# A change to a kernel

A Trainium2 kernel in raw Bass. Each change is traced through the code before it is run; then its result is given, and at the end why.

## The inputs

From the reference program:

~~~python
D_MODEL = 1024
BATCH = 1
SEQ = 512
DEPTH = 2
GRID_W = 64
CTX_LEN = 256
N_MIXERS = 4
KIND_POOL = 0
KIND_CONV = 1
KIND_MLA = 2
KIND_DIFF = 3
ATTN_KINDS = (KIND_MLA, KIND_DIFF)
Q_BLOCK = 128
ROPE_BASE = 10000.0
NORM_EPS = 1e-6
D_FF = 4 * D_MODEL
POOL_WINDOWS = (2, 4, 8, 16)
POOL_GROUP = D_MODEL // len(POOL_WINDOWS)
CONV_WIDTH = 3
MLA_HEADS = D_MODEL // 128
MLA_NOPE = 128
MLA_ROPE = 64
MLA_V = 128
MLA_Q_LORA = 3 * D_MODEL // 8
MLA_KV_LORA = D_MODEL // 4
MLA_SCALE = (MLA_NOPE + MLA_ROPE) ** -0.5
DIFF_HEADS = D_MODEL // 128
DIFF_HEAD_DIM = D_MODEL // (2 * DIFF_HEADS)
DIFF_SCALE = DIFF_HEAD_DIM ** -0.5
kernel_name = "hybrid_interleaved_diffusion_trunk"
_drawn_inputs = setup_inputs
def setup_inputs(seed: int = 0) -> dict:
    key = jax.random.key(seed)
    k = jax.random.split(key, 24)
    def nrm(i, shape, scale):
        return jax.random.normal(k[i], shape, jnp.float32) * scale
    n_pool = len(range(KIND_POOL, DEPTH, N_MIXERS))
    n_conv = len(range(KIND_CONV, DEPTH, N_MIXERS))
    n_mla = len(range(KIND_MLA, DEPTH, N_MIXERS))
    n_diff = len(range(KIND_DIFF, DEPTH, N_MIXERS))
    D = D_MODEL
    return dict(
        x=nrm(0, (BATCH, SEQ, D), 1.0),
        c=nrm(1, (BATCH, D), 1.0),
        ctx=nrm(2, (BATCH, CTX_LEN, D), 1.0),
        c_ctx=nrm(3, (D,), 1.0),
        ada_w=nrm(4, (DEPTH, D, 6 * D), 0.5 * D ** -0.5),
        ada_b=nrm(5, (DEPTH, 6 * D), 0.02),
        norm_g=1.0 + nrm(6, (DEPTH, 4, D), 0.05),
        ffn_w1=nrm(7, (DEPTH, D, D_FF), D ** -0.5),
        ffn_w2=nrm(8, (DEPTH, D_FF, D), D_FF ** -0.5),
        pool_w=nrm(9, (n_pool, len(POOL_WINDOWS), POOL_GROUP, POOL_GROUP), POOL_GROUP ** -0.5),
        pool_scale=1.0 + nrm(10, (n_pool, D), 0.1),
        conv_in_w=nrm(11, (n_conv, D, 3 * D), D ** -0.5),
        conv_w=nrm(12, (n_conv, CONV_WIDTH, D), CONV_WIDTH ** -0.5),
        conv_out_w=nrm(13, (n_conv, D, D), D ** -0.5),
        mla_w_down=nrm(14, (n_mla, D, MLA_Q_LORA + MLA_KV_LORA + MLA_ROPE), D ** -0.5),
        mla_g_q=1.0 + nrm(15, (n_mla, MLA_Q_LORA), 0.05),
        mla_g_kv=1.0 + nrm(16, (n_mla, MLA_KV_LORA), 0.05),
        mla_w_uq=nrm(17, (n_mla, MLA_Q_LORA, MLA_HEADS * (MLA_NOPE + MLA_ROPE)), MLA_Q_LORA ** -0.5),
        mla_w_ukv=nrm(18, (n_mla, MLA_KV_LORA, MLA_HEADS * (MLA_NOPE + MLA_V)), MLA_KV_LORA ** -0.5),
        mla_w_o=nrm(19, (n_mla, MLA_HEADS * MLA_V, D), (MLA_HEADS * MLA_V) ** -0.5),
        diff_w_qkv=nrm(20, (n_diff, D, 3 * D), D ** -0.5),
        diff_lambda=nrm(21, (n_diff, 4, DIFF_HEAD_DIM), 0.1),
        diff_g_subln=1.0 + nrm(22, (n_diff, 2 * DIFF_HEAD_DIM), 0.05),
        diff_w_o=nrm(23, (n_diff, D, D), D ** -0.5),
    )
def setup_inputs(seed=0):
    import zlib
    import numpy as np
    out = dict(_drawn_inputs(seed))
    spreads = {}
    factors = {}
    for name, (base, spread) in spreads.items():
        noise = np.random.default_rng([zlib.crc32(name.encode()), seed]).standard_normal(out[name].shape)
        drawn = base * np.exp(spread * noise) if base else spread * noise
        out[name] = __import__('jax').numpy.asarray(drawn.astype(out[name].dtype))
    for name, factor in factors.items():
        out[name] = (out[name] * factor).astype(out[name].dtype)
    return out
~~~

## The kernel

This version passes the check below. Parts that the changes do not touch are left out, as marked.

~~~python
from contextlib import ExitStack
import concourse.bass as bass
from concourse import mybir
F32 = mybir.dt.float32
F32R = mybir.dt.float32r
ALU = mybir.AluOpType
ACT = mybir.ActivationFunctionType
P = 128
D = 1024
NC = D // P
T = 512
NT = T // P
FF = 4096
EPS = 1e-6
WINDOWS = (2, 4, 8, 16)
GROUP = D // len(WINDOWS)
UK, UN = 4, 512
BANKS = UN // P
QUARTERS = 4
QF = FF // QUARTERS
Q_UNITS = 8
POOL_U = 0
FFN_U = (1, 1 + 4 * Q_UNITS + 16)
CONV_U = 1 + 4 * Q_UNITS
OUT_U = CONV_U + 12
UNITS = FFN_U[1] + 4 * Q_UNITS
RAW_SLOTS = 2
CV_GROUPS = (0, 1, 3, 4)
CV_COLS = (0, 256, 128, 384)
SHIFT_M, SCALE_M, GATE_M, SHIFT_F, SCALE_F, GATE_F = range(6)
FIRST_SEGS = (SCALE_M, SHIFT_M, GATE_M, SCALE_F, SHIFT_F)
LATER_SEGS = 7
ADA_SLOTS = 3
ADA_FIRST = len(FIRST_SEGS) * NC
ADA_DVE = 3 * NC
ADA_Q = 2 * LATER_SEGS
LOOP_Q = QUARTERS - 1
LAST_STEPS = (3, 3, 3, 3, 2, 0, 0, 0)
ADA_ORDER = (*range(2 * NC), *range(ADA_DVE, ADA_DVE + 4), *range(2 * NC, ADA_DVE), *range(ADA_DVE + 4, ADA_FIRST))
Y_SLOTS = 2
ORDER_SLOTS = (0, 1, 2, 5, 6) + tuple(i % 5 if i < 4 * NC else i % 3 for i in range(5, ADA_FIRST))
FIRST_SLOTS = tuple(ORDER_SLOTS[ADA_ORDER.index(a)] for a in range(ADA_FIRST))
V_ADA_B = 0
V_NORM_G = 2 * 6 * NC
V_POOL = V_NORM_G + 2 * 4 * NC
V_CONV = V_POOL + NC
V_C = V_CONV + 3 * NC
V_END = V_C + NC
R_BANK, R2_BANK, Y_BANK, XV_BANK = 6, 5, (0, 7, 7, 7), (1, 4, 4)
ADA_STEPS = (4, 4, 4, 6, 7, 8, 10, 12, 16)
ROW_BANKS = (6, 3)
def trunk(nc, x, c, ada_w, ada_b, norm_g, ffn_w1, ffn_w2, pool_w, pool_scale, conv_in_w, conv_w, conv_out_w, out):
    with ExitStack() as ctx:
        def sb(name, shape, dt=F32):
            return ctx.enter_context(nc.sbuf_tensor(name, shape, dt))
        def sem(name):
            return ctx.enter_context(nc.semaphore(name))
# ... lines 58 to 77 left out
        xx_t = sb("xx_t", [P, 5, NT])
        ident = sb("ident", [P, P])
        ones = sb("ones", [P, P])
        eps = sb("eps", [P, 1])
        note = sb("note", [P, 2])
        a_by_w = sb("a_by_w", [P, NC])
        ps = ctx.enter_context(nc.psum_tensor("ps", [P, 8, T], F32))
# ... lines 85 to 95 left out
        def ada_slot(a):
            s = FIRST_SLOTS[a]
            if s >= 5:
                return y[:, 2 * s - 6:2 * s - 4, :].rearrange("p a t -> p (a t)")
            return ada_raw[:, s, :] if s < ADA_SLOTS else raw[:, 1, (s - ADA_SLOTS) * D:(s - ADA_SLOTS + 1) * D]
        def ada_value(a):
            return 16 * ORDER_SLOTS[:ADA_ORDER.index(a) + 1].count(FIRST_SLOTS[a])
        flat = ada_sum[:, :, :].rearrange("p s d -> p (s d)")
        cgate = flat[:, 0:2 * T].rearrange("p (s t) -> p s t", s=2)
# ... lines 105 to 114 left out
        unit_done, bank_done = sem("unit_done"), sem("bank_done")
        ada_used, ada_cols, mod_step, mod_ready, sums_zero = sem("ada_used"), sem("ada_cols"), sem("mod_step"), sem("mod_ready"), sem("sums_zero")
        bands_step, bands_ready = sem("bands_step"), sem("bands_ready")
        xn_ready, xn_turned, windowed, window_copied = sem("xn_ready"), sem("xn_turned"), sem("windowed"), sem("window_copied")
# ... lines 119 to 128 left out
        h_norm, h_full, h_hi, h_lo = sem("h_norm"), sem("h_full"), sem("h_hi"), sem("h_lo")
        c_copied, cu_ready, cu_pad = sem("c_copied"), sem("cu_ready"), sem("cu_pad")
        z_mid, z_left, z_ready = sem("z_mid"), sem("z_left"), sem("z_ready")
        gated, g_hi, g_lo = sem("gated"), sem("g_hi"), sem("g_lo")
        x_back, x_back_copied = sem("x_back"), sem("x_back_copied")
        out_turned, out_made = sem("out_turned"), sem("out_made")
        block = ctx.enter_context(nc.Block())
        def pair(u):
            return (u - 1) // 2
        def unit_wait(eng, first, pairs):
            if first:
                eng.wait_ge(unit_done, pairs + 1)
            else:
                eng.wait_ge(bank_done, NC + BANKS * (pairs + 1))
        def raw_value(u):
            n = 0
            for v in range(u % 2, u + 1, 2):
                n += 32 if CONV_U <= v < OUT_U and (v - CONV_U) // 2 in CV_GROUPS else 16
            return n
        def col(base, chunk):
            return vec[:, base + chunk:base + chunk + 1]
        GATES = ((0, 2), (0, 5), (1, 2), (1, 5))
        INPUTS = ((0, 3), (1, 0), (1, 3))
        VECTORS = ((0, 0, SCALE_M, 0), (1, 0, SHIFT_M, 1),
                   (2, 0, GATE_M, 5),
                   (None, 0, SCALE_F, 2), (None, 0, SHIFT_F, 7),
                   (0, 0, GATE_F, 0),
                   (1, 1, SHIFT_M, 1), (2, 1, SCALE_M, 2), (3, 1, GATE_M, 3),
                   (4, 1, SHIFT_F, 1), (5, 1, SCALE_F, 2), (6, 1, GATE_F, 3))
        AT_BOUNDARY = ((3, 4, None), (6, 7, 8), (9, 10, 11))
        GATE_MADE = (3, 6, 9, 12)
        INPUT_MADE = (5, 8, 11)
        SECOND = (None, CONV_U + 1, FFN_U[1] + 1)
        def add_wait(eng, sem_x, value):
            if isinstance(value, int) and value <= 0:
                return
            eng.wait_ge(sem_x, value)
        def split_wait(eng, u, q=0):
            eng.wait_ge(w_lo_ready, q * Q_UNITS + (u + 1))
        def ada_landed(i, last):
            n = [FIRST_SLOTS.count(s) for s in range(ADA_SLOTS)]
            if last:
                return 16 * (n[i % 3] + (LOOP_Q * LATER_SEGS if i % 3 < 2 else 0) + i // 3 + 1)
            return 16 * (n[i % 2] + i // 2 + 1)
        def last_units(j):
            at = sum(LAST_STEPS[:j])
            return range(at, at + LAST_STEPS[j])
        def raw_cols(slot, cols=slice(0, UN)):
            return raw[:, slot, :].rearrange("p (k n) -> p k n", k=UK)[:, :, cols]
        def w_rows(w):
            return w.rearrange("(k p) n -> p k n", p=P)
        @block.sync
        def _(sp):
            sp.dma_start(vec_rows[0:V_NORM_G, 0, :], ada_b.rearrange("l (r p) -> (l r) p", p=P)).then_inc(vec_in, 16)
            at = 0
            for v, n in ((norm_g.rearrange("l g (r p) -> (l g r) p", p=P), V_POOL - V_NORM_G),
                         (pool_scale.rearrange("l (r p) -> (l r) p", p=P), NC),
                         (conv_w.rearrange("l w (r p) -> (l w r) p", p=P), 3 * NC),
                         (c.rearrange("l (r p) -> (l r) p", p=P), NC)):
                sp.dma_start(vec_rows[at:at + n, 1, :], v).then_inc(vec_in, 16)
                at += n
            for j in range(NT):
                sp.dma_start(x_tok[:, j, :], x[0, j * P:(j + 1) * P, :]).then_inc(x_in[j], 16)
            def load_ada(i):
                a = ADA_ORDER[i]
                if ORDER_SLOTS[i] in ORDER_SLOTS[:i]:
                    before = ADA_ORDER[max(b for b in range(i) if ORDER_SLOTS[b] == ORDER_SLOTS[i])]
                    if before >= ADA_DVE:
                        sp.wait_ge(ada_rows, before - ADA_DVE + 1)
                    else:
                        sp.wait_ge(ada_used, before + 1)
                seg, k = FIRST_SEGS[a // NC], a % NC
                sp.dma_start(ada_slot(a), ada_w[0, k * P:(k + 1) * P, seg * D:(seg + 1) * D]).then_inc(ada_in[FIRST_SLOTS[a]], 16)
            def load_mlp(layer, q, j):
                u = FFN_U[layer] + j
                if u > 1 or not isinstance(q, int):
                    sp.wait_ge(w_lo_ready, q * Q_UNITS + (u - 1))
                if j < 4:
                    src = ffn_w1[layer, (j % 2) * UK * P:(j % 2 + 1) * UK * P,
                                 bass.ds(q * QF + (j // 2) * UN, UN)]
                else:
                    src = ffn_w2[layer, bass.ds(q * QF + (j % 2) * UK * P, UK * P),
                                 (j // 2 - 2) * UN:(j // 2 - 1) * UN]
                sp.dma_start(raw_cols(u % 2), w_rows(src)).then_inc(raw_in[u % 2], 16)
            for a in range(ADA_SLOTS + Y_SLOTS):
                load_ada(a)
            sp.wait_ge(x_turned, NC)
            sp.wait_ge(x_sq, NT)
            sp.wait_ge(xn_ready, NT)
            for a in range(ADA_SLOTS + Y_SLOTS, 2 * NC):
                load_ada(a)
            sp.dma_start(raw[:, 0, :].rearrange("p (g n) -> p g n", g=2 * len(WINDOWS)),
                         pool_w[0].rearrange("g (k p) n -> p (g k) n", p=P)).then_inc(raw_in[0], 16)
            for a in range(2 * NC, 4 * NC + 2):
                load_ada(a)
            sp.wait_ge(ada_rows, max(a for a in ADA_ORDER[:4 * NC] if FIRST_SLOTS[a] >= ADA_SLOTS) - ADA_DVE + 1)
            load_mlp(0, 0, 0)
            for a in range(4 * NC + 2, ADA_FIRST):
                load_ada(a)
            with sp.Fori(0, LOOP_Q) as q:
                for j in range(1, Q_UNITS):
                    load_mlp(0, q, j)
                load_mlp(0, q + 1, 0)
            for j in range(1, Q_UNITS):
                load_mlp(0, LOOP_Q, j)
            for u in range(CONV_U, FFN_U[1]):
                split_wait(sp, u - 2)
                if u < OUT_U:
                    g, kk = (u - CONV_U) // 2, (u - CONV_U) % 2
                    rows = conv_in_w[0, kk * UK * P:(kk + 1) * UK * P, :]
                    if g in CV_GROUPS:
                        n = CV_GROUPS.index(g) * UN // 2
                        for i in (0, 1):
                            sp.dma_start(raw_cols(u % 2, slice(i * UN // 2, (i + 1) * UN // 2)),
                                         w_rows(rows[:, (1 + i) * D + n:(1 + i) * D + n + UN // 2])).then_inc(raw_in[u % 2], 16)
                    else:
                        n = (g // 3) * UN
                        sp.dma_start(raw_cols(u % 2), w_rows(rows[:, n:n + UN])).then_inc(raw_in[u % 2], 16)
                else:
                    g, kk = (u - OUT_U) // 2, (u - OUT_U) % 2
                    sp.dma_start(raw_cols(u % 2), w_rows(conv_out_w[0, kk * UK * P:(kk + 1) * UK * P,
                                                                    g * UN:(g + 1) * UN])).then_inc(raw_in[u % 2], 16)
            with sp.Fori(0, QUARTERS) as q:
                for j in range(Q_UNITS):
                    load_mlp(1, q, j)
            for half in range(2):
                for j in range(NT):
                    sp.wait_ge(out_made, half * NT + j + 1)
                    sp.dma_start(out[0, j * P:(j + 1) * P, half * T:(half + 1) * T],
                                 x_tok[:, j, half * T:(half + 1) * T]).then_inc(out_done, 16)
            sp.wait_ge(out_done, 16 * 2 * NT)
        @block.tensor
        def _(pe):
            def multiply(u, q, hi, lo, chunks, need, rows_first=False, cols=None):
                first = (u - 1) % 2 == 0
                banks = [BANKS * (pair(u) % 2) + m for m in range(BANKS)]
                cols = cols or [m * P for m in range(BANKS)]
                split_wait(pe, u, q)
                def products(kk, m):
                    n = kk * UN + cols[m]
                    a, b = w_hi[:, u % 2, n:n + P], w_lo[:, u % 2, n:n + P]
                    o = ps[:, banks[m], :]
                    nc.tensor.matmul(o, a, hi[:, chunks[kk], :], start=first and kk == 0, stop=False)
                    nc.tensor.matmul(o, a, lo[:, chunks[kk], :], start=False, stop=False)
                    return nc.tensor.matmul(o, b, hi[:, chunks[kk], :], start=False, stop=not first and kk == UK - 1)
                if first or rows_first:
                    for kk in range(UK):
                        need(kk)
                        for m in range(BANKS):
                            last = products(kk, m)
                            if not first and kk == UK - 1:
                                last.then_inc(bank_done, 1)
                    if first:
                        last.then_inc(unit_done, 1)
                else:
                    need(UK - 1)
                    for m in range(BANKS):
                        for kk in range(UK):
                            last = products(kk, m)
                        last.then_inc(bank_done, 1)
            def mlp_unit(layer, q, j):
                u = FFN_U[layer] + j
                half = UK * (j % 2)
                chunks = [half + kk for kk in range(UK)]
                if j < 4:
                    multiply(u, q, in_hi, in_lo, chunks,
                             lambda kk, n=NC * (1 + 2 * layer) + half: pe.wait_ge(h_lo, n + kk + 1), rows_first=j == 1)
                else:
                    multiply(u, q, mid_hi, mid_lo, chunks,
                             lambda kk, n=layer * QUARTERS * NC + half: pe.wait_ge(hid_lo, q * NC + (n + kk + 1)))
            def stat_cols(bank, at, src):
                for j in range(NT):
                    mm = nc.tensor.matmul(ps[:, bank, at + j:at + j + 1], src[:, j * P:(j + 1) * P], ones[:, 0:1],
                                          start=True, stop=True)
                return mm
            def broadcast(k):
                pe.wait_ge(diag_ready, k)
                nc.tensor.matmul(ps[:, R_BANK if k % 2 else R2_BANK, :], ones[:, :], diag_y if k % 2 else diag_x,
                                 start=True, stop=True).then_inc(bcast_done, 1)
            def reduce_vector(i):
                s, _, _, bank = VECTORS[i]
                if s is None:
                    pe.wait_ge(row_copied, 2 * (i - 3) + 2)
                    for m in range(NC):
                        mm = nc.tensor.matmul(ps[:, bank, m:m + 1], ada_row[:, i - 3, m * P:(m + 1) * P], ones[0:1, 0:1],
                                              start=True, stop=True)
                    mm.then_inc(ada_cols, 1)
                    return
                pe.wait_ge(ada_used, NC * (i + 1) if i < 3 else ADA_DVE + QUARTERS * ADA_Q)
                for m in range(NC):
                    mm = nc.tensor.matmul(ps[:, bank, m:m + 1], ada_sum[:, s, m * P:(m + 1) * P], ones[:, 0:1],
                                          start=True, stop=True)
                mm.then_inc(ada_cols, 1)
            def ada_unit(a):
                i, k = a // NC - 3, a % NC
                pe.wait_ge(ada_in[FIRST_SLOTS[a]], ada_value(a))
                for half in range(2):
                    mm = nc.tensor.matmul(ps[0:1, ROW_BANKS[i] + half, :], silu_t[:, 3, k:k + 1],
                                          ada_slot(a)[:, half * T:(half + 1) * T], start=k == 0, stop=k == NC - 1)
                mm.then_inc(ada_rows, 1)
            def boundary(b):
                if b in (1, 2):
                    if b == 1:
                        pe.wait_ge(y_sum, NC * (QUARTERS - 1) + 4)
                    else:
                        pe.wait_ge(v_ready, NC * b + 4)
                    for i in AT_BOUNDARY[b]:
                        reduce_vector(i)
                pe.wait_ge(v_ready, NC * (b + 1))
                pe.wait_ge(yy_added, (NC - 1) * (b + 1))
                stat_cols(Y_BANK[b], 0, sums[:, 0, :]).then_inc(yy_cols, 1)
                if b == 0:
                    reduce_vector(4)
                pe.wait_ge(xv_added, (NC - 1) * (b + 1))
                stat_cols(XV_BANK[b], 0, sums[:, 1, :])
                stat_cols(XV_BANK[b], NT, sums[:, 2, :]).then_inc(xv_cols, 1)
                broadcast(2 * b + 1)
                broadcast(2 * b + 2)
            def turn_block(bank, src, half, j):
                for i in range(NC // 2):
                    tr = nc.tensor.transpose(ps[:, bank, i * P:(i + 1) * P], src[:, half * NC // 2 + i, j * P:(j + 1) * P], ident[:, :])
                return tr
            def result():
                pe.wait_ge(y_sum, NC * (2 * QUARTERS - 1) + 4)
                for j in range(NT):
                    turn_block(j, xs, 0, j).then_inc(x_back, 1)
                pe.wait_ge(v_ready, NC * 4)
                pe.wait_ge(yy_added, (NC - 1) * 4)
                stat_cols(Y_BANK[3], 0, sums[:, 0, :]).then_inc(yy_cols, 1)
                for half in range(2):
                    for j in range(NT):
                        if half == 1:
                            pe.wait_ge(x_back_copied, j + 1)
                            turn_block(j, xs, 1, j).then_inc(x_back, 1)
                            pe.wait_ge(out_made, j + 1)
                        elif j == Y_BANK[3] - NT:
                            pe.wait_ge(rms_ready, 8)
                        turn_block(NT + j, y, half, j).then_inc(out_turned, 1)
            pe.wait_ge(consts_ready, 2)
            pe.wait_ge(vec_in, 16 * 5)
            for s, (n, at) in enumerate(((V_NORM_G, 0), (V_END - V_NORM_G, V_NORM_G))):
                tr = nc.tensor.transpose(ps[:, 5, at:at + n], vec_rows[0:n, s, :], ident[0:n, 0:n])
            tr.then_inc(vec_turned, 1)
            for j in range(NT):
                pe.wait_ge(x_in[j], 16)
            for n in range(NC):
                if n >= 4:
                    pe.wait_ge(x_copied, n - 3)
                for j in range(NT):
                    tr = nc.tensor.transpose(ps[:, n % 4, j * P:(j + 1) * P], x_tok[:, j, n * P:(n + 1) * P], ident[:, :])
                tr.then_inc(x_turned, 1)
            pe.wait_ge(xn_ready, NT)
            pe.wait_ge(bands_ready, 1)
            for n in range(NC):
                g = n // 2
                if n >= 2:
                    pe.wait_ge(window_copied, n - 1)
                for j in range(NT):
                    own = ends[0][:, g, :] if j == 0 else ends[1][:, g, :] if j == NT - 1 else bands[:, g, P:2 * P]
                    parts = [(j, own)]
                    if j > 0:
                        parts.append((j - 1, bands[:, g, 2 * P:3 * P]))
                    if j < NT - 1 and WINDOWS[g] > 2:
                        parts.append((j + 1, bands[:, g, 0:P]))
                    for i, (src, table) in enumerate(parts):
                        mm = nc.tensor.matmul(ps[:, 6 + n % 2, j * P:(j + 1) * P], xn_tok[:, src, n * P:(n + 1) * P], table,
                                              start=i == 0, stop=i == len(parts) - 1)
                mm.then_inc(windowed, 1)
                if n == 5:
                    pe.wait_ge(x_copied, NC)
                    reduce_vector(0)
            def turn_xn(n):
                if n >= 2:
                    pe.wait_ge(pool_h, n - 1)
                for j in range(NT):
                    tr = nc.tensor.transpose(ps[:, 3 + n % 2, j * P:(j + 1) * P], xn_tok[:, j, n * P:(n + 1) * P], ident[:, :])
                tr.then_inc(xn_turned, 1)
            turn_xn(0)
            turn_xn(1)
            reduce_vector(1)
            pe.wait_ge(window_copied, NC)
            ada_unit(ADA_DVE)
            turn_xn(2)
            ada_unit(ADA_DVE + 1)
            turn_xn(3)
            ada_unit(ADA_DVE + 2)
            ada_unit(ADA_DVE + 3)
            pe.wait_ge(w_lo_ready, 1)
            for n in range(NC):
                if n < 2:
                    turn_xn(2 * n + 4)
                    turn_xn(2 * n + 5)
                if n == 3:
                    reduce_vector(2)
                if n >= 3:
                    pe.wait_ge(y_copied, n - 2)
                g, bank = n // 2, ps[:, n % 3, :]
                for kk in range(2):
                    pe.wait_ge(h_lo, 2 * g + kk + 1)
                    at = (2 * g + kk) * GROUP + (n % 2) * P
                    a, b = w_hi[:, 0, at:at + P], w_lo[:, 0, at:at + P]
                    nc.tensor.matmul(bank, a, in_hi[:, 2 * g + kk, :], start=kk == 0, stop=False)
                    nc.tensor.matmul(bank, a, in_lo[:, 2 * g + kk, :], start=False, stop=False)
                    mm = nc.tensor.matmul(bank, b, in_hi[:, 2 * g + kk, :], start=False, stop=kk == 1)
                mm.then_inc(bank_done, 1)
                for a in range(ADA_STEPS[n], ADA_STEPS[n + 1]):
                    ada_unit(ADA_DVE + a)
                if n == NC - 1:
                    reduce_vector(3)
            boundary(0)
            with pe.Fori(0, LOOP_Q) as q:
                for j in range(Q_UNITS):
                    mlp_unit(0, q, j)
            for j in range(Q_UNITS):
                if j == 6:
                    pe.wait_ge(y_sum, NC * LOOP_Q + 1)
                    reduce_vector(5)
                mlp_unit(0, LOOP_Q, j)
            boundary(1)
            for g in range(6):
                for kk in (0, 1):
                    multiply(CONV_U + 2 * g + kk, 0, in_hi, in_lo, [UK * kk + i for i in range(UK)],
                             lambda i, n=NC * 2 + UK * kk: pe.wait_ge(h_lo, n + i + 1), rows_first=g == 0,
                             cols=CV_COLS if g in CV_GROUPS else None)
            for g in range(2):
                for kk in (0, 1):
                    multiply(OUT_U + 2 * g + kk, 0, mid_hi, mid_lo, [UK * kk + i for i in range(UK)],
                             lambda i, n=UK * kk: pe.wait_ge(g_lo, n + i + 1))
            boundary(2)
            with pe.Fori(0, QUARTERS) as q:
                for j in range(Q_UNITS):
                    mlp_unit(1, q, j)
            result()
        @block.scalar
        def _(act):
            def split_hi(u, q=0):
                raw_at = raw_value(u + Q_UNITS * q) if isinstance(q, int) else q * (16 * Q_UNITS // 2) + raw_value(u)
                act.wait_ge(raw_in[u % 2], raw_at)
                if u == 2:
                    act.wait_ge(bank_done, NC)
                elif u > 2:
                    unit_wait(act, (u - 3) % 2 == 0, q * (Q_UNITS // 2) + pair(u - 2))
                nc.scalar.activation(w_hi[:, u % 2, :], raw[:, u % 2, :], ACT.Copy).then_inc(w_hi_ready, 1)
            def finish(b, n, src, scale=1.0):
                layer, g = GATES[b]
                if n >= 3:
                    act.wait_ge(xv_added if b < 3 else yy_added, (NC - 1) * b + n - 2)
                to = sums if n == 0 else work[:, n % 2]
                nc.scalar.activation(to[:, 0, :], src, ACT.Square, scale=scale).then_inc(y_sq, 1)
                if b == 0:
                    nc.scalar.activation(y[:, n, :], src, ACT.Copy, scale=scale).then_inc(y_copied, 1)
                    act.wait_ge(y_copied, n + 1)
                    src = y[:, n, :]
                act.wait_ge(y_sq, NC * b + n + 1)
                act.wait_ge(mod_ready, GATE_MADE[b])
                nc.scalar.activation(y[:, n, :], src, ACT.Copy, scale=mod[:, layer, g, n:n + 1]).then_inc(v_ready, 1)
                if b < 3:
                    act.wait_ge(v_ready, NC * b + n + 1)
                    nc.scalar.activation(to[:, 2, :], y[:, n, :], ACT.Square).then_inc(v_sq, 1)
            def root(k):
                if k % 2:
                    act.wait_ge(yy_cols, k // 2 + 1)
                    to, src = rms_y, ps[:, Y_BANK[k // 2], 0:NT]
                else:
                    if k == 0:
                        act.wait_ge(x_sq, NT)
                    else:
                        act.wait_ge(xx_ready, k // 2)
                    to, src = rms_x, xx[:, :]
                nc.scalar.activation(to[:, 0, :], src, ACT.Sqrt, bias=eps[:, 0:1], scale=1.0 / D).then_inc(rms_ready, 1)
            def load_ada(q, units, slots):
                for i in units:
                    act.wait_ge(ada_used, q * ADA_Q + ADA_DVE + (i + 1 - slots if i >= slots else 0))
                    seg, kk = i % LATER_SEGS, i // LATER_SEGS
                    rows = bass.ds(q * 2 * P + kk * P, P)
                    src = (ada_w[0, rows, GATE_F * D:(GATE_F + 1) * D] if seg == 0 else
                           ada_w[1, rows, (seg - 1) * D:seg * D])
                    act.dma_start(ada_raw[:, i % slots, :], src).then_inc(ada_in[i % slots], 16)
            def hidden(layer, q, j):
                for m in range(BANKS):
                    n = BANKS * (j // 2) + m
                    i = layer * QUARTERS * NC + n
                    act.wait_ge(bank_done, q * (BANKS * Q_UNITS // 2) + (NC + BANKS * pair(FFN_U[layer] + j) + m + 1))
                    if i >= 2:
                        act.wait_ge(hid_lo, q * NC + (i - 1))
                    nc.scalar.activation(relu[:, n % 2, :], ps[:, BANKS * (j // 2) + m, :], ACT.Relu).then_inc(relu_done, 1)
                    act.wait_ge(relu_done, q * NC + (i + 1))
                    nc.scalar.activation(mid_hi[:, n, :], relu[:, n % 2, :], ACT.Square).then_inc(hid_hi, 1)
            def mlp_quarter(layer, q, last=False):
                b = 1 + 2 * layer
                for j in range(Q_UNITS):
                    u = FFN_U[layer] + j
                    if last and layer == 0 and j == 0:
                        load_ada(q, (2,), 3)
                    if j == 3:
                        hidden(layer, q, j)
                    if last and j == 7:
                        for n in range(4, NC):
                            act.wait_ge(y_sum, NC * (QUARTERS * (layer + 1) - 1) + n + 1)
                            finish(b, n, y[:, n, :])
                    elif not (last and u + Q_UNITS * q + 2 >= UNITS):
                        split_hi(u + 2, q)
                    if j == 1:
                        hidden(layer, q, j)
                    if last and j == 5:
                        for n in range(4):
                            act.wait_ge(y_sum, NC * (QUARTERS * (layer + 1) - 1) + n + 1)
                            finish(b, n, y[:, n, :])
                    if layer == 0:
                        if last and j < Q_UNITS - 1:
                            load_ada(q, last_units(j + 1), 3)
                        elif not last and j + 1 < LATER_SEGS:
                            load_ada(q, (2 * j + 2, 2 * j + 3), 2)
                        elif not last and j + 1 == Q_UNITS:
                            load_ada(q + 1, (0, 1), 2)
            def boundary(b):
                root(2 * b + 1)
                if b == 0:
                    copy_row(1)
                else:
                    split_hi(SECOND[b])
                root(2 * b + 2)
                layer, a = INPUTS[b]
                act.wait_ge(mod_ready, INPUT_MADE[b])
                for n in range(NC):
                    act.wait_ge(h_norm, NC * b + n + 1)
                    nc.scalar.activation(y[:, n, :], y[:, n, :], ACT.Identity, bias=mod[:, layer, a + 1, n:n + 1],
                                         scale=mod[:, layer, a, n:n + 1]).then_inc(h_full, 1)
                    act.wait_ge(h_full, NC * b + n + 1)
                    nc.scalar.activation(in_hi[:, n, :], y[:, n, :], ACT.Copy).then_inc(h_hi, 1)
                    if b == 0 and n == 1:
                        split_hi(2)
            def copy_row(i):
                act.wait_ge(ada_rows, NC * (i + 1))
                for half in range(2):
                    nc.scalar.activation(ada_row[:, i, half * T:(half + 1) * T], ps[0:1, ROW_BANKS[i] + half, :],
                                         ACT.Copy).then_inc(row_copied, 1)
# ... lines 566 to 584 left out
            split_hi(POOL_U)
            act.wait_ge(mod_ready, 2)
            act.wait_ge(mean_scale, 1)
            for i in range(NC + 1):
# ... lines 589 to 610 left out
            with act.Fori(0, LOOP_Q) as q:
                mlp_quarter(0, q)
            mlp_quarter(0, LOOP_Q, last=True)
            boundary(1)
            for g in range(6):
# ... lines 616 to 641 left out
            with act.Fori(0, LOOP_Q) as q:
                mlp_quarter(1, q)
            mlp_quarter(1, LOOP_Q, last=True)
            act.wait_ge(w_lo_ready, UNITS)
            for half in range(2):
# ... lines 647 to 652 left out
        def _(dve):
            def split_lo(u, q=0):
                dve.wait_ge(w_hi_ready, q * Q_UNITS + (u + 1))
                nc.vector.tensor_tensor(w_lo[:, u % 2, :], raw[:, u % 2, :], w_hi[:, u % 2, :].bitcast(F32), ALU.subtract).then_inc(w_lo_ready, 1)
            def first_ada(a):
                s, k = a // NC, a % NC
                dve.wait_ge(ada_in[FIRST_SLOTS[a]], ada_value(a))
                if k:
                    dve.wait_ge(ada_used, a)
                    nc.vector.scalar_tensor_tensor(out=ada_sum[:, s, :], in0=ada_slot(a), scalar=silu_t[:, 3, k:k + 1],
                                                   in1=ada_sum[:, s, :], op0=ALU.mult, op1=ALU.add).then_inc(ada_used, 1)
                else:
                    nc.vector.tensor_scalar(ada_sum[:, s, :], ada_slot(a), silu_t[:, 3, 0:1], None, ALU.mult).then_inc(ada_used, 1)
            def later_ada(q, units, last):
                dve.wait_ge(sums_zero, 1)
                for i in units:
                    slots = 3 if last else 2
                    dve.wait_ge(ada_in[i % slots], (0 if last else q * (16 * LATER_SEGS)) + ada_landed(i, last))
                    dve.wait_ge(ada_used, q * ADA_Q + (ADA_DVE + i - LATER_SEGS + 1))
                    k, s = q * 2 + i // LATER_SEGS, i % LATER_SEGS
                    nc.vector.scalar_tensor_tensor(out=ada_sum[:, s, :], in0=ada_raw[:, i % slots, :], scalar=silu_t[:, 3, bass.ds(k, 1)],
                                                   in1=ada_sum[:, s, :], op0=ALU.mult, op1=ALU.add).then_inc(ada_used, 1)
            made = [0]
            def make_mod(i):
                _, layer, seg, bank = VECTORS[i]
                dve.wait_ge(ada_cols, i + 1)
                src = ps[:, bank, 0:NC]
                bias = vec[:, V_ADA_B + (layer * 6 + seg) * NC:V_ADA_B + (layer * 6 + seg + 1) * NC]
                mlp = seg >= SHIFT_F
                if seg in (SHIFT_M, SHIFT_F):
                    nc.vector.tensor_tensor(mod[:, layer, 3 * mlp + 1, :], src, bias, ALU.add).then_inc(mod_ready, 1)
                    return
                nc.vector.tensor_tensor(mod_t[:, layer, seg, :], src, bias, ALU.add).then_inc(mod_step, 1)
# ... lines 686 to 689 left out
                nc.vector.scalar_tensor_tensor(out=mod[:, layer, 3 * mlp + 2 * gate, :], in0=mod_t[:, layer, seg, :],
                                               scalar=0.0 if gate else 1.0, in1=vec[:, g:g + NC], op0=ALU.add,
                                               op1=ALU.mult).then_inc(mod_ready, 1)
            def reciprocal_rms(k):
                rms, diag = (rms_y, diag_y) if k % 2 else (rms_x, diag_x)
                dve.wait_ge(rms_ready, k + 1)
                nc.vector.reciprocal(rms[:, 1, :], rms[:, 0, :]).then_inc(rcp_ready, 1)
                dve.wait_ge(rcp_ready, k + 1)
                if k in (0, 7):
                    return
                for j in range(NT):
                    op = nc.vector.tensor_scalar(diag[:, j, :], ident[:, :], rms[:, 1, j:j + 1], None, ALU.mult)
                op.then_inc(diag_ready, 1)
            def add_squares(n, ready, value, before):
                dve.wait_ge(ready, value)
                add_wait(dve, yy_added, before)
                nc.vector.tensor_tensor(sums[:, 0, :], sums[:, 0, :], work[:, n % 2, 0, :], ALU.add).then_inc(yy_added, 1)
# ... lines 707 to 732 left out
            def boundary(b):
                first, second, third = AT_BOUNDARY[b]
                if b > 0:
                    make_mod(first)
                    make_mod(second)
                    make_mod(third)
                reciprocal_rms(2 * b + 1)
                new_xx(b)
                reciprocal_rms(2 * b + 2)
                if b == 0:
                    make_mod(first)
                dve.wait_ge(bcast_done, 2 * b + 1)
                def normed(n):
                    nc.vector.tensor_tensor(y[:, n, :], y[:, n, :], ps[:, R_BANK, :], ALU.mult).then_inc(y_norm, 1)
                def low(n):
                    dve.wait_ge(h_hi, NC * (b + 1) + n + 1)
                    nc.vector.tensor_tensor(in_lo[:, n, :], y[:, n, :], in_hi[:, n, :].bitcast(F32), ALU.subtract).then_inc(h_lo, 1)
                normed(0)
                for n in range(NC):
                    dve.wait_ge(y_norm, NC * b + n + 1)
                    nc.vector.tensor_tensor(xs[:, n, :], xs[:, n, :], y[:, n, :], ALU.add).then_inc(x_new, 1)
                    if n + 1 < NC:
                        normed(n + 1)
                    if n == 0:
                        dve.wait_ge(bcast_done, 2 * b + 2)
                    dve.wait_ge(x_new, NC * b + n + 1)
                    nc.vector.tensor_tensor(y[:, n, :], xs[:, n, :], ps[:, R2_BANK, :], ALU.mult).then_inc(h_norm, 1)
                    if b == 0 and n == 0:
                        make_mod(second)
                    if n > 0:
                        low(n - 1)
                    if n in ((0, 6) if b == 0 else (4,)):
                        dve.wait_ge(w_lo_by_pool, b + 1 + (b > 0 or n == 6))
                        nc.vector.tensor_copy(note[:, 1:2], note[:, 0:1]).then_inc(w_lo_ready, 1)
                low(NC - 1)
            def result():
                reciprocal_rms(7)
                for half in range(2):
                    for j in range(NT):
                        dve.wait_ge(out_turned, half * NT + j + 1)
                        dve.wait_ge(x_back_copied, half * NT + j + 1)
                        rows = x_tok[:, j, half * T:(half + 1) * T]
                        nc.vector.scalar_tensor_tensor(out=rows, in0=ps[:, NT + j, :], scalar=rms_y[:, 1, j:j + 1], in1=rows, op0=ALU.mult, op1=ALU.add).then_inc(out_made, 1)
            def hidden(layer, q, j):
                for m in range(BANKS):
                    n = BANKS * (j // 2) + m
                    i = layer * QUARTERS * NC + n
                    dve.wait_ge(hid_hi, q * NC + (i + 1))
                    nc.vector.tensor_tensor(relu[:, n % 2, :], relu[:, n % 2, :], relu[:, n % 2, :], ALU.mult).then_inc(hid_sq, 1)
                    dve.wait_ge(hid_sq, q * NC + (i + 1))
                    nc.vector.tensor_tensor(mid_lo[:, n, :], relu[:, n % 2, :], mid_hi[:, n, :].bitcast(F32), ALU.subtract).then_inc(hid_lo, 1)
            def mlp_quarter(layer, q, last=False):
                b = 1 + 2 * layer
                for j in range(Q_UNITS):
# ... lines 787 to 808 left out
                    if layer == 0:
                        if last and LAST_STEPS[j]:
                            later_ada(q, last_units(j), True)
                        elif not last and j < LATER_SEGS:
                            later_ada(q, (2 * j, 2 * j + 1), False)
# ... lines 814 to 828 left out
            make_mod(1)
            dve.wait_ge(mod_ready, 2)
            for g, w in enumerate(WINDOWS):
                op = nc.vector.tensor_scalar(a_by_w[:, 2 * g:2 * g + 2], mod[:, 0, 0, 2 * g:2 * g + 2], 1.0 / w, None, ALU.mult)
# ... lines 833 to 849 left out
            with dve.Fori(0, LOOP_Q) as q:
                mlp_quarter(0, q)
            mlp_quarter(0, LOOP_Q, last=True)
            boundary(1)
            dve.wait_ge(cu_pad, 1)
# ... lines 855 to 886 left out
            with dve.Fori(0, LOOP_Q) as q:
                mlp_quarter(1, q)
            mlp_quarter(1, LOOP_Q, last=True)
            result()
        @block.gpsimd
        def _(pool):
            nc.gpsimd.memset(ident[:, :], 0.0).then_inc(ident_zero, 1)
            nc.gpsimd.memset(ones[:, :], 1.0).then_inc(consts_ready, 1)
            pool.wait_ge(ident_zero, 1)
            nc.gpsimd.affine_select(out=ident[:, :], in_=ident[:, :], compare_op=ALU.not_equal, fill=1.0, base=0,
                                    pattern=[[-1, P]], channel_multiplier=1).then_inc(consts_ready, 1)
            nc.gpsimd.memset(eps[:, :], EPS).then_inc(eps_ready, 1)
            steps = [0]
            def step(op):
                steps[0] += 1
                op.then_inc(bands_step, 1)
                pool.wait_ge(bands_step, steps[0])
            def split_lo(u):
                pool.wait_ge(w_hi_ready, u + 1)
                nc.gpsimd.tensor_tensor(w_lo[:, u % 2, :], raw[:, u % 2, :], w_hi[:, u % 2, :].bitcast(F32), ALU.subtract).then_inc(w_lo_by_pool, 1)
# ... lines 907 to 936 left out
_INS = ['x', 'c', 'ada_w', 'ada_b', 'norm_g', 'ffn_w1', 'ffn_w2', 'pool_w', 'pool_scale', 'conv_in_w', 'conv_w', 'conv_out_w']
def kernel(**inputs):
# ... lines 939 to 944 left out
    for name in _INS:
        a = _np.ascontiguousarray(inputs[name])
        arrays[f"in_{name}_dram"] = a
        args.append(nc.dram_tensor(f"in_{name}_dram", a.shape, _mybir.dt.from_np(a.dtype), kind="ExternalInput").ap())
    args.append(nc.dram_tensor("out_dram", (1, T, D), _mybir.dt.float32, kind="ExternalOutput").ap())
# ... lines 950 to 953 left out
~~~

## The check

Each version is built for the chip and then run in the instruction-level simulator with its race detector on. The run must end, and the outputs must be finite and agree with the reference within bounds. A version can fail by a data race, a semaphore race, a deadlock, NaN or inf, wrong values, a read of memory that it has not written, or a refusal by the build. The simulator fills memory that was never written with NaN and refuses most reads of bytes that still belong to an earlier tile.

## Change 1, to the kernel above

~~~diff
--- before.py
+++ after.py
@@ -326,6 +326,9 @@
                     mm = nc.tensor.matmul(ps[0:1, ROW_BANKS[i] + half, :], silu_t[:, 3, k:k + 1],
                                           ada_slot(a)[:, half * T:(half + 1) * T], start=k == 0, stop=k == NC - 1)
                 mm.then_inc(ada_rows, 1)
+            def keep_warm(bank, count):
+                for _ in range(count):
+                    nc.tensor.matmul(ps[:, bank, 0:P], ones[:, :], ident[:, :], start=True, stop=True)
             def boundary(b):
                 if b in (1, 2):
                     if b == 1:
@@ -334,16 +337,19 @@
                         pe.wait_ge(v_ready, NC * b + 4)
                     for i in AT_BOUNDARY[b]:
                         reduce_vector(i)
+                    pe.wait_ge(mod_ready, 6 * b - 3 * (b - 1))
+                    keep_warm(0, 14)
                 pe.wait_ge(v_ready, NC * (b + 1))
                 pe.wait_ge(yy_added, (NC - 1) * (b + 1))
                 stat_cols(Y_BANK[b], 0, sums[:, 0, :]).then_inc(yy_cols, 1)
-                if b == 0:
-                    reduce_vector(4)
                 pe.wait_ge(xv_added, (NC - 1) * (b + 1))
                 stat_cols(XV_BANK[b], 0, sums[:, 1, :])
                 stat_cols(XV_BANK[b], NT, sums[:, 2, :]).then_inc(xv_cols, 1)
                 broadcast(2 * b + 1)
+                if b == 0:
+                    reduce_vector(4)
                 broadcast(2 * b + 2)
+                keep_warm(0 if b else 3, 12 if b else 12)
             def turn_block(bank, src, half, j):
                 for i in range(NC // 2):
                     tr = nc.tensor.transpose(ps[:, bank, i * P:(i + 1) * P], src[:, half * NC // 2 + i, j * P:(j + 1) * P], ident[:, :])
~~~

### Trace

1. The hunks in order:
   - New helper `keep_warm(bank, count)`: `count` matmuls into `ps[:, bank, 0:P]` from `ones` and `ident`, `start=True, stop=True`, no increment.
   - In `boundary(b)` for b = 1, 2, after the vector reductions: a PE wait on `mod_ready` and `keep_warm(0, 14)`.
   - For b = 0, `reduce_vector(4)` (bank 7, `ada_cols`) moves from before the `xv_added` wait to between the two broadcasts.
   - At the end: `keep_warm` of 12 in bank 3 (b = 0) or bank 0 (b = 1, 2).

2. Operands. `ones` and `ident` are [128,128] F32, and PE executes `pe.wait_ge(consts_ready, 2)` at its start. The output is 128 fp32 columns, 512 bytes of one 2 KiB bank. `broadcast` already pairs `ones` with an F32 moving operand. Shapes and memories are legal.

3. The new wait value `6 * b - 3 * (b - 1)` is 6 at b = 1 and 9 at b = 2. Each `make_mod` adds one, all from DVE. Vectors 0 to 5 give 6; `GATE_MADE[1]` is 6, so ACT's `finish(1, n)` needs the same value. DVE's boundary(1) makes 6, 7, 8, giving 9. Could this block? Vector 5's reduction is issued at j == 6 of the last quarter, before boundary(1); vectors 6 to 8 are reduced in boundary(1), before boundary(2). Neither wait depends on a later PE instruction.

4. Bank 0 at b = 1. Last quarter units u = 1..8 have pairs 0..3; pair 2 (j = 4, 5) fills banks 0-3 and pair 3 fills 4-7. Readers of bank 0 are the y accumulation and `make_mod(5)`, whose vector lies in bank 0. `pe.wait_ge(y_sum, NC * (QUARTERS - 1) + 4)` is 28, covering the four chunks of banks 0-3. `mod_ready` 6 follows `make_mod(5)`: its first op reads PSUM into `mod_t`, its last reads `mod_t` and increments. The lines between are left out, but the last op comes after the first on DVE and consumes its result. Thus bank 0 has no reader left.

5. Other vectors at b = 1: 6, 7, 8 sit in banks 1, 2, 3, where DVE may be reading while PE writes bank 0. Collision is by bank and quadrant in the Trainium skill's PSUM page; these banks differ. At b = 2 the vectors 9, 10, 11 also use 1, 2, 3.

6. Bank 0 at b = 2. `OUT_U` is 45, pair 22, banks 0-3; pair 23 takes 4-7. The wait is `v_ready` >= 20, the finish of chunks 0..3. In the printed `finish`, the Square precedes the scaled Copy carrying `v_ready`, and a `y_sq` wait lies between them, so both reads of a PSUM source have ended. The call for b = 2 is left out; the same wait already guards banks 1-3, written by the old reductions. Bank 0 belongs to the earliest chunk, n = 0.

7. The moved reduction. Does its delay form a cycle? PE now does `yy_cols` 1, `xv_cols` 1, broadcast(1), reduce 4, broadcast(2). ACT: `root(1)` needs `yy_cols` 1, `copy_row(1)` needs `ada_rows` 16 (issued in the pool section), then `root(2)` needs `xx_ready` 1. DVE: `reciprocal_rms(1)` gives `diag_ready` 1, `new_xx(0)` (partly left out), `reciprocal_rms(2)`, `make_mod(3)` with `ada_cols` 4 from before boundary(0), then `bcast_done`. `make_mod(4)` needs `ada_cols` 5, asked only after `bcast_done` 2. Reduction 4 needs `row_copied` 4, from ACT before root(2). Every requirement points backward.

8. Banks around the move. Broadcast(1) writes bank 6; `copy_row(0)` finished with 6 and 7, since `reduce_vector(3)` waited for `row_copied` 2. `copy_row(1)` may still read 3 and 4 then, harmless to bank 6. Reduction 4 writes bank 7 while DVE may read bank 6 in `normed(0)`: separate banks. Count order is kept too: vector 4 is still the fifth `ada_cols` increment.

9. `keep_warm(3, 12)` at b = 0. Bank 3 is half of row 1, read by `copy_row(1)`; PE passed `row_copied` 4 in reduction 4, now ahead. Pool products used `n % 3`, banks 0-2. `turn_xn` bank 3 preceded the row, and statistics use 0 and 1. Concurrent readers are on 1, 5, 6, 7.

10. Closing `keep_warm(0, 12)` at b = 1, 2: statistics sit in banks 7 and 4, broadcasts in 6 and 5, vectors in 1-3. First trip of the following unit has `start=first and kk == 0` into bank 0 on the same PE queue. The skill gives matmuls program-order completion, so the dummy data is overwritten. No accumulation group is open in bank 0 for its `first_mm` to clear.

11. Weighing: no race, cycle or stale count was found. The riskiest new access is the first `keep_warm(0, 14)` at b = 1 against `make_mod(5)` reading bank 0, closed by `pe.wait_ge(mod_ready, ...)` at 6. Residual doubt lies in the omitted b = 2 readers. The forecast is a pass.

Verdict before the run: it passes the check (chance of passing: 91 in 100).

### Result

The version passed the check.

## Why change 1 passed

A near version failed with a data race:

~~~text
PsumBankConflict: PSUM bank conflict (core 0): PE WRITE(ps) and the earlier DVE READ(ps) both use PSUM bank 0, partitions 0-31, and nothing orders them: the earlier instruction is DVE instruction #312 and engine PE is only synchronized with DVE instructions through #311.
Prior Instruction I-4893 : DVE TensorTensor wait:S[ada_cols]>=6 out=[dt.float32@mod_t_set+40:[[96, 128], [1, 8]]] in=[dt.float32@ps_set:[[4096, 128], [1, 8]], dt.float32@vec_set+40:[[200, 128], [1, 8]]] op=AluOpType.add  update:S[mod_step]++1
[cut]
~~~

From that version to this one:

~~~diff
--- before.py
+++ after.py
@@ -338,4 +338,5 @@
                     for i in AT_BOUNDARY[b]:
                         reduce_vector(i)
+                    pe.wait_ge(mod_ready, 6 * b - 3 * (b - 1))
                     keep_warm(0, 14)
                 pe.wait_ge(v_ready, NC * (b + 1))
~~~

The most fragile place is the first `keep_warm(0, 14)` at b = 1. PE writes bank 0 there, while DVE's `make_mod(5)` reads vector 5 from that bank: `(0, 0, GATE_F, 0)`. The waits already passed do not cover that read. `y_sum` at 28 only reports the accumulated chunks.

The near version shows it. The DVE TensorTensor waits `ada_cols>=6`, reads `ps_set` at bank 0, writes `mod_t_set+40` (layer 0, segment 5, 8 columns) and only updates `mod_step`. PE was synchronized through #311, and the read is #312.

The one added line, `pe.wait_ge(mod_ready, 6 * b - 3 * (b - 1))`, waits for 6 at b = 1. That increment comes from the last op of `make_mod(5)`, a later compute op on DVE than the PSUM read, so the PSUM read is complete. At b = 2 the value is 9, reached by vectors 6 to 8.

The rule is in the message and in the Trainium skill's PSUM page: two engines must not use one bank and quadrant unordered. The dummy products do no harm to data, because the next unit starts bank 0 with `start=first and kk == 0` on the same queue. The bank 3 batch follows `row_copied` 4, which `reduce_vector(4)` waits for.

The trace in hindsight. The forecast was right. Step 4 decided it: it named `make_mod(5)` as the bank 0 reader that `y_sum` alone leaves open and tied it to `mod_ready` 6. The near version's message names that same read. One statement is false: step 9 lists the concurrent readers as banks 1, 5, 6 and 7; bank 1 does not belong there, because DVE reads it in `new_xx(0)`, before `reciprocal_rms(2)`, and bank 2 is left out. `make_mod(3)` reads vector 3 from bank 2, and on DVE it comes after `reciprocal_rms(2)`, whose `diag_ready` 2 is all that `broadcast(2)` waits for, so this read may run beside `keep_warm(3, 12)`. The slip does no harm, because bank 2 is not bank 3. Recounted: 6 and 9 for the new wait, 28 for `y_sum`, 20 for `v_ready`, pair 22 for `OUT_U` 45, and 4 for `row_copied`. Step 4 relied on the part of `make_mod` left out between its two ops; the message confirms the first op. Step 6 relied on the unseen call of `finish` at b = 2, and step 7 on part of `new_xx`. The pass settles those doubts for the simulator; no chip run is shown.

To carry over. When dummy matmuls are added into a PSUM bank, list every other engine's last access to that bank, read or write, small vector reads included, and find what orders PE after each of them, such as a PE wait on an increment of that access or of a later compute instruction on its engine.
